# A change to a kernel

A Trainium2 kernel in raw Bass for eight cores. Each change is traced through the code before it is run; then its result is given, and at the end why.

## The inputs

From the reference program:

~~~python
D_MODEL = 1024
BATCH = 1
SEQ = 1024
DEPTH = 2
CHUNK = 64
HEAD_DIM = 64
A_HEADS = 8
A_LEFT_CHUNKS = 8
A_MAX_REL = 256
B_Q_HEADS = 8
B_KV_HEADS = 2
B_GROUP = B_Q_HEADS // B_KV_HEADS
B_WINDOW = 128
B_LEFT_CHUNKS = B_WINDOW // CHUNK - 1
ROPE_THETA = 10000.0
RMS_EPS = 1e-6
WIDTH_A = A_HEADS * HEAD_DIM
WIDTH_B = B_Q_HEADS * HEAD_DIM
KV_WIDTH_B = B_KV_HEADS * HEAD_DIM
SPLITS = (WIDTH_A, WIDTH_A, WIDTH_A, WIDTH_A, WIDTH_B, KV_WIDTH_B, KV_WIDTH_B, WIDTH_B, D_MODEL, D_MODEL)
D_IN = sum(SPLITS)
kernel_name = "hybrid_chunked_relbias_swa_sink_gated_merge"
_drawn_inputs = setup_inputs
def setup_inputs(seed: int = 0) -> dict:
    key = jax.random.key(seed)
    ks = jax.random.split(key, 10)
    x = jax.random.normal(ks[0], (BATCH, SEQ, D_MODEL), jnp.float32)
    offsets = jax.random.randint(ks[1], (BATCH,), 0, 100000, dtype=jnp.int32)
    positions = offsets[:, None] + jnp.arange(SEQ, dtype=jnp.int32)[None, :]
    norm_g = 1.0 + 0.05 * jax.random.normal(ks[2], (DEPTH, D_MODEL), jnp.float32)
    w_in = jax.random.normal(ks[3], (DEPTH, D_MODEL, D_IN), jnp.float32) * D_MODEL ** -0.5
    rel_bias = 0.5 * jax.random.normal(ks[4], (DEPTH, A_HEADS, 2 * A_MAX_REL + 1), jnp.float32)
    sinks = 0.5 * jax.random.normal(ks[5], (DEPTH, B_Q_HEADS), jnp.float32)
    w_a_out = jax.random.normal(ks[6], (DEPTH, WIDTH_A, D_MODEL), jnp.float32) * WIDTH_A ** -0.5
    w_b_out = jax.random.normal(ks[7], (DEPTH, WIDTH_B, D_MODEL), jnp.float32) * WIDTH_B ** -0.5
    w_out = jax.random.normal(ks[8], (DEPTH, D_MODEL, D_MODEL), jnp.float32) * D_MODEL ** -0.5
    final_g = 1.0 + 0.05 * jax.random.normal(ks[9], (D_MODEL,), jnp.float32)
    return {"x": x, "positions": positions, "norm_g": norm_g, "w_in": w_in,
            "rel_bias": rel_bias, "sinks": sinks, "w_a_out": w_a_out,
            "w_b_out": w_b_out, "w_out": w_out, "final_g": final_g}
def setup_inputs(seed=0):
    import zlib
    import numpy as np
    out = dict(_drawn_inputs(seed))
    spreads = {}
    factors = {'norm_g': 6.359, 'sinks': 8.0}
    for name, (base, spread) in spreads.items():
        noise = np.random.default_rng([zlib.crc32(name.encode()), seed]).standard_normal(out[name].shape)
        drawn = base * np.exp(spread * noise) if base else spread * noise
        out[name] = __import__('jax').numpy.asarray(drawn.astype(out[name].dtype))
    for name, factor in factors.items():
        out[name] = (out[name] * factor).astype(out[name].dtype)
    return out
~~~

## The kernel

This version passes the check below. Parts that the changes do not touch are left out, as marked.

~~~python
from collections import namedtuple
from contextlib import ExitStack
import concourse.bass as bass
import numpy as np
from concourse import mybir
F32 = mybir.dt.float32
F32R = mybir.dt.float32r
I32 = mybir.dt.int32
ACT = mybir.ActivationFunctionType
ALU = mybir.AluOpType
CORES = 8
P = 128
DEPTH = 2
SEQ = 1024
D = 1024
CHUNK = 64
HD = 64
HEADS = 8
LEFT = {"A": 4, "B": 1}
A_MAX_REL = 256
WIDTH = HEADS * HD
KV_HEADS = 2
KVW = KV_HEADS * HD
HALF = HD // 2
# ... lines 25 to 29 left out
KC = D // P
ST = SEQ // P
HP = HEADS // 2
COL = dict(zip(("qA", "kA", "vA", "zA", "qB", "kB", "vB", "zB", "gA", "gB"),
               np.cumsum([0, WIDTH, WIDTH, WIDTH, WIDTH, WIDTH, KVW, KVW, WIDTH, D]).tolist()))
QT = ([3, 4, 5, 6, 7], [7])
KT = ([0, 1, 2, 3, 4, 5, 6, 7], [3, 4, 5, 6, 7])
KBT = ([2, 3, 4, 5, 6, 7], [6, 7])
NQ = [len(q) * P for q in QT]
NA = 3
NB = 5 * P
HT = ([3, 4, 5, 6, 7, 0, 1, 2], [3, 4, 5, 6, 7])
HT0 = (0, len(HT[0]))
ROOTS = [(0, [3], 1), (0, [4], 2), (0, [5], 3), (0, [6, 7], 5), (0, [0, 1, 2], 8),
         (1, [3, 4, 5], 26), (1, [6, 7], 28), (2, [7], 32)]
ROOT1 = 5
SW = (LEFT["A"] + 1) * P
TW = 2 * A_MAX_REL + 1
EXT = SW + P - 1
# ... lines 49 to 54 left out
    units = []
    for l in range(DEPTH):
        i = 0
        for which in "AB":
# ... lines 59 to 66 left out
OF_LAYER = [[t for t in UNITS if t.l == l] for l in range(DEPTH)]
END = [OF_LAYER[l][-1].g + 1 for l in range(DEPTH)]
FIRST_B = [[t for t in OF_LAYER[l] if t.which == "B"][0].i for l in range(DEPTH)]
# ... lines 70 to 74 left out
BLOCKS = [[("vA", 0), ("vA", 1), ("kA", 0), ("qA", 0), ("kA", 1), ("qA", 1), ("kA", 2), ("qA", 2), ("vA", 2), ("vA", 3),
# ... lines 76 to 82 left out
NW = len(BLOCKS[0])
W = {(l, *b): l * NW + i for l in range(DEPTH) for i, b in enumerate(BLOCKS[l])}
def block_id(n):
    kind, i = BLOCKS[n // NW][n % NW]
# ... lines 87 to 102 left out
PIECES, PN = [], {}
def add_piece(l, kind, a, b, blocks, tiles):
    PN[l, kind, a, b] = len(PIECES)
# ... lines 106 to 108 left out
    return [add_piece(l, "V", half, t, [("vA", 2 * half), ("vA", 2 * half + 1)], [t]) for t in tiles]
# ... lines 110 to 115 left out
def qb_pieces(l, half):
    tiles = ([3, 4], [5, 6], [7]) if l == 0 else ([7],)
    return [add_piece(l, "QB", half, i, [("qB", 2 * half), ("qB", 2 * half + 1)], ts) for i, ts in enumerate(tiles)]
# ... lines 119 to 132 left out
V_FIRST = [v_pieces(0, 0, HT[0]), None]
# ... lines 134 to 143 left out
V_FIRST[1] = [n for t in HT[1] for half in range(2) for n in v_pieces(1, half, [t])]
QA = [add_piece(1, "QA", half, 0, [("qA", 2 * half), ("qA", 2 * half + 1)], [7]) for half in range(2)]
# ... lines 146 to 160 left out
LAG_T, LAG_V, LAG_Y = 2, 3, 4
# ... lines 162 to 169 left out
for x in PIECES:
    if x.n in ENDS:
        latest[x.l] = OUT_AT[x.n] = max(latest[x.l], ENDS[x.n] + (x.kind in STAGED))
def rank(kinds):
    no, out = 0, {}
    for x in PIECES:
        if x.kind in kinds:
# ... lines 177 to 183 stand in the diff
    return [x.n for x in PIECES if x.l == l and x.kind in STAGED and ENDS.get(x.n) == s]
def out_at(l, s):
    return [x.n for x in PIECES if x.l == l and OUT_AT.get(x.n) == s]
FIRST_USE, LAST_PIECE = {}, {}
for x in PIECES:
# ... lines 189 to 222 left out
O_UNITS = ([(c, t) for c in range(4) for t in ([3, 4, 5], [6, 7])], [(c, [7]) for c in range(4)])
def last_unit(l, b):
    which, p = "AB"[b // HP], b % HP
# ... lines 226 to 231 left out
def build(nc, x, positions, norm_g, weights, rel_bias, sinks, final_g, rope_freq, pad, out):
    ctx = ExitStack()
    with ctx:
        base = (nc.sbuf_base + 1023) // 1024 * 1024 - 512
        def at(name, shape, dt, kb):
            return nc.alloc_sbuf_tensor_at(name, shape, dt, offset=base + int(kb * 1024))
        def sem(name):
            return ctx.enter_context(nc.semaphore(name))
        def wait(eng, s, value):
            if value > 0:
                eng.wait_ge(s, value)
# ... lines 243 to 249 left out
        xt = at("xt", [P, ST, D], F32, 156)
        xr = at("xr", [P, NB // P, D], F32, 136)
        xs7 = at("xs7", [P, D], F32, 108)
        junk = [at("junk0", [P, 2, D], F32, 128), at("junk1", [P, 2, 256], F32, 60), at("junk2", [P, 2, 256], F32, 102)]
        table = at("table", [DEPTH * HEADS, TW], F32, 136)
# ... lines 255 to 271 stand in the diff
        rc = [at("rc0", [P, 512], F32, 156), at("rc1", [P, 256], F32, 100)]
        rs = [at("rs0", [P, 512], F32, 158), at("rs1", [P, 256], F32, 186.5)]
        ya = at("ya", [P, HP, NB], F32, 178)
        yb = at("yb", [P, HP, NB], F32, 88)
        z_act = [at(f"z_act{i}", [P, NB], F32, 170 + 2.5 * i) for i in range(2)]
        yg = [[at("yg_hi", [P, KC, NB], F32R, 136), at("yg_lo", [P, KC, NB], F32R, 156)],
              None]
        mg = [[at("mg0_hi", [P, KC, NB], F32R, 40), at("mg0_lo", [P, KC, NB], F32R, 88)],
# ... lines 280 to 287 left out
        pad_bc = at("pad_bc", [P, SEQ], F32R, 196)
# ... lines 289 to 294 left out
        ones = at("ones", [P, P], F32R, 205.5)
# ... lines 296 to 309 left out
        acc = ctx.enter_context(nc.psum_tensor("acc", [P, 8, 512], F32))
        ext_dram = nc.dram_tensor("ext_dram", [DEPTH * HEADS, EXT + 1], F32, kind="Internal").ap()
# ... lines 312 to 314 left out
        x_in = [sem(f"x_in{m}") for m in range(ST)]
        x_res = [sem(f"x_res{m}") for m in range(ST)]
# ... lines 317 to 354 left out
        def used(n):
# ... lines 356 to 358 left out
            kind, b = BLOCKS[l][i]
# ... lines 360 to 374 left out
        def bank(n):
            return acc[:, 5 + n % 3, :]
        def turned(n):
            return bank(n).rearrange("p (b s) -> p b s", b=2)
        def rows_of(u):
            return slice(u * HD, u * HD + HD)
        def s_of(t):
            return s_buf[t.l][t.i % len(s_buf[t.l])]
        def s_pair(t):
            return s_of(t)[:, 0:528].rearrange("p (u c) -> p u c", u=2)
# ... lines 385 to 391 stand in the diff
            return acc[:, 2 + g % 2, :]
        def y_place(t, u):
            cols = slice((t.m - QT[t.l][0]) * P, (t.m - QT[t.l][0] + 1) * P)
            if t.l == 1:
                return y1[rows_of(u), t.p + (HP if t.which == "B" else 0), :]
            return (ya if t.which == "A" else yb)[rows_of(u), t.p, cols]
# ... lines 398 to 405 left out
        def v_piece(t, m):
            return PN[t.l, "V", t.p // 2, m]
        def k_cols(x):
            if x.l == 1:
                return slice(320 * x.b, 320 * x.b + 320)
            return slice(0, NA * P) if x.b == 0 else slice(NA * P + 320 * (x.b - 1), NA * P + 320 * x.b)
        def k_moving(x):
            return [h[:, :, :] for h in hTa] if x.l == 0 and x.b == 0 else h_cols(x.b - (x.l == 0))
        def k_buffer(x):
            return k_st[x.l][x.a % 2 if x.l == 0 else x.a]
# ... lines 416 to 421 left out
        GA, BA, GB, BB = [acc[:, 2 * i:2 * i + 2, 0:320] for i in (0, 1, 3, 2)]
# ... lines 423 to 428 left out
        def last_of_pair(l, which, p):
            return [t for t in UNITS if (t.l, t.which, t.p) == (l, which, p)][-1]
        block = ctx.enter_context(nc.Block())
        @block.sync
        def _(sp):
            x_v = x.rearrange("(m p) c -> p m c", p=P)
            def load(n):
                if FORMER[n] is not None:
                    sp.wait_ge(*used(FORMER[n]))
                elif n >= OUT1:
                    sp.wait_ge(av_done, OF_LAYER[1][FIRST_B[1]].g)
# ... lines 440 to 442 left out
                elif n >= 18:
                    sp.wait_ge(av_done, OF_LAYER[0][FIRST_B[0]].g)
# ... lines 445 to 449 left out
            def load_bias(h):
                sp.wait_ge(bias_out[0 if h < BIAS_BUFS else 1 if h < HEADS else 2], 16)
                sp.dma_start(bias[h % BIAS_BUFS][:, :], bias_dram[h]).then_inc(bias_in[h % BIAS_BUFS], 16)
            def bias_rows(i, first, end):
                src = bass.AP(ext_dram.tensor, first * (EXT + 1) + P - 1, [[EXT + 1, end - first], [-1, P], [1, SW]])
                sp.dma_start(bias_dram[first:end], src).then_inc(bias_out[i], 16)
# ... lines 456 to 465 left out
            sp.dma_start(nsink, sinks.to_broadcast([P, DEPTH * HEADS])).then_inc(sinks_in, 16)
# ... lines 467 to 480 left out
            def steps(l):
                for s in range(STEP0[l], STEPS[l]):
# ... lines 483 to 488 left out
                    for h in range(l * HEADS + BIAS_BUFS, (l + 1) * HEADS):
                        former = last_of_head(h - BIAS_BUFS)
                        if former.i == s:
                            sp.wait_ge(mx_done, former.g + 1)
                            load_bias(h)
            steps(0)
            for n in range(LATE0, NW - 2):
                load(n)
                if n == LATE0 + 8:
                    sp.wait_ge(yg_l, 2 * HP)
# ... lines 499 to 508 left out
            sp.wait_ge(qk_done, END[1])
# ... lines 510 to 512 left out
            for half in range(2):
                sp.wait_ge(fin_y, half + 1)
# ... lines 515 to 518 left out
        def _(pool):
# ... lines 520 to 525 left out
            def split_hi(n):
                if hi_engine(n) == "pool":
                    raw, hi, _ = w_parts(n)
                    pool.wait_ge(*landed(n))
                    pool.tensor_scalar(hi, raw, 1.0, 1.0, ALU.mult, ALU.mult).then_inc(hi_pool, 1)
            def split_lo(n):
                if lo_engine(n) == "pool":
                    raw, hi, lo = w_parts(n)
                    pool.wait_ge(*hi_done(n))
                    pool.tensor_tensor(lo, raw, hi.bitcast(F32), ALU.subtract).then_inc(lo_pool, 1)
# ... lines 536 to 564 left out
            def sinks_of(t):
                former = t.g - len(s_buf[t.l])
                if t.i >= len(s_buf[t.l]):
                    pool.wait_ge(tr_done, GROUP0[former + 1])
# ... lines 569 to 590 left out
            def steps(l):
                units = OF_LAYER[l]
# ... lines 593 to 615 left out
        def _(pe):
            def mm3(dst, stat, mov, first, last):
                pe.matmul(dst, stat[0], mov[0], start=first, stop=False)
                pe.matmul(dst, stat[0], mov[1], start=False, stop=False)
                return pe.matmul(dst, stat[1], mov[0], start=False, stop=last)
            def h_transposes(l, i):
                pe.wait_ge(xs_done, HT0[l] + i + 1)
                if i >= 2:
                    pe.wait_ge(ht_lo, HT0[l] + i - 1)
                elif l == 1:
                    pe.wait_ge(x_new, 5 + i)
                t = HT[l][i]
                src = xs7[:, :] if l == 1 and t == QT[1][0] else x_tile(l, t)
# ... lines 629 to 642 stand in the diff
                    pe.wait_ge(g2_out, G2_NO[m])
            def piece(n, first, end):
                x = PIECES[n]
                if first == 0:
                    for w in x.blocks:
# ... lines 648 to 651 left out
                for c in range(first, end):
                    j, k = divmod(c, KC)
                    if x.tiles[0] is None:
                        mov = k_moving(x) if x.kind == "K" else h_cols(x.b)
                        mm = mm3(bank(n)[:, 0:mov[0].shape[2]], w_one(x.blocks[0], k), [v[:, k, :] for v in mov],
                                 k == 0, k == KC - 1)
                    elif whole(x.blocks[0]):
                        mm = pe.matmul(bank(n)[:, 0:256], h7[:, k, :], whole_pair(x.blocks[0], k), start=k == 0, stop=k == KC - 1)
                    else:
# ... lines 661 to 663 left out
                        mm = mm3(bank(n)[:, 256 * j:256 * j + 256], [v[:, k, :] for v in h_rows(t)],
                                 w_pair(x.blocks[0], k), k == 0, k == KC - 1)
                if end == KC * len(x.tiles):
                    mm.then_inc(pj_done, 1)
            def turn(n):
# ... lines 669 to 671 left out
                for cb in range(wide // P):
                    for j in range(len(x.tiles)):
                        mm = pe.transpose(turned(n)[:, cb, j * P:j * P + P],
                                          rc[x.l][:, j * wide + cb * P:j * wide + cb * P + P], ident[:, :])
                mm.then_inc(rt_ps, 1)
            def qk(t):
                if t.g == END[0]:
                    pe.wait_ge(ht_lo, HT0[1] + len(HT[1]))
                    pe.wait_ge(h7_set, 1)
                if t.i == 0 and t.l == 0:
                    pe.wait_ge(masks_set, MASK_STEPS)
# ... lines 683 to 697 stand in the diff
                        if a < own:
                            end = min(b, own)
                            pe.matmul(scores_psum(t)[:, a:end], ones[:, :], pad_bc[:, t.keys[0] * P + a:t.keys[0] * P + end],
                                      start=False, stop=False)
                        mm = pe.matmul(dst, q[:, 1, :], k[:, k0 + a:k0 + b], start=False, stop=True)
                    mm.then_inc(qk_done, 1)
                    return
# ... lines 705 to 715 stand in the diff
                                       start=part == 0, stop=part == 1)
                mm.then_inc(qk_done, 1)
            def tr(t):
                pe.wait_ge(pr_done, t.g + 1)
                for i, (first, k) in enumerate(parts_of(t)):
                    g = GROUP0[t.g] + i
                    wait(pe, pl_done, g - 1)
                    if t.which == "A":
                        for j in range(k):
                            a = (first + j) * P
                            mm = pe.transpose(tr_bank(g)[:, j * P:j * P + P], s_of(t)[:, a:a + P], ident[:, :])
                    else:
                        for j in range(2):
                            for u in range(2):
                                mm = pe.transpose(tr_bank(g)[:, (2 * j + u) * P:(2 * j + u + 1) * P],
                                                  s_pair(t)[:, u, j * P:j * P + P], ident[:, :])
# ... lines 732 to 737 stand in the diff
                    for j, m in enumerate(t.keys):
                        v = v_tile(t.l, t.p // 2, m)[:, t.p % 2, 2 * t.u:2 * t.u + 2, :].rearrange("p i c -> p (i c)")
                        mm = pe.matmul(acc[:, 4, 0:256], v, pt[t.g % 2][:, j, :, :], start=j == 0,
                                       stop=j == len(t.keys) - 1)
                else:
                    for u in range(2):
                        for j, m in enumerate(t.keys):
                            v = vb_st[t.l][:, m - KBT[t.l][0], t.p // 2, 1 - u:3 - u, :].rearrange("p i c -> p (i c)")
                            mm = pe.matmul(acc[:, 4, 256 * u:256 * u + 256], v, ptb[t.g % 2][:, j, :, u, :],
                                           start=j == 0, stop=j == 1)
                mm.then_inc(av_done, 1)
            def steps(l):
                units = OF_LAYER[l]
# ... lines 751 to 761 left out
            def gates_and_branches():
                pe.wait_ge(mx_done, END[0])
                pe.wait_ge(pl_done, GROUP0[END[0]])
                pe.wait_ge(pj_out, max(v for n, v in OUT_NO.items() if PIECES[n].l == 0))
                for i in range(KC):
                    for br, name in enumerate(("gA", "gB")):
                        n = W[0, name, i]
                        pe.wait_ge(*split_done(n))
                        wait(pe, sig_done, 2 * (i - 1) + br + 1)
                        for h in range(2):
                            mov = h_cols(h)
                            for k in range(KC):
                                mm = mm3((GA, GB)[br][:, h, :], w_one(n, k), [v[:, k, :] for v in mov], k == 0, k == KC - 1)
                        mm.then_inc(g_done, 1)
                    n = W[0, "ab", i]
                    pe.wait_ge(*split_done(n))
                    if i == 0:
                        pe.wait_ge(y_done, END[0])
                        pe.wait_ge(yg_l, 2 * HP)
                    for br in range(2):
                        wait(pe, mm_done, 3 * (i - 1) + br + 1)
                        for h in range(2):
                            for k in range(4):
                                mov = [v[:, 4 * br + k, 320 * h:320 * h + 320] for v in yg[0]]
                                mm = mm3((BA, BB)[br][:, h, :], w_one(n, 4 * br + k), mov, k == 0, k == 3)
                        mm.then_inc(yo_done, 1)
            def out_products():
                for f, (c, tiles) in enumerate(O_UNITS[0]):
# ... lines 790 to 796 left out
                    for j, t in enumerate(tiles):
                        rows = slice((t - NA) * P, (t - NA + 1) * P)
                        for k in range(KC):
                            if f == 0 and j == 0:
                                pe.wait_ge(mg_l, k + 1)
                            mm = mm3(o_psum(0, f)[:, 256 * j:256 * j + 256], [v[:, k, rows] for v in mg[0]], w_pair(n, k),
                                     k == 0, k == KC - 1)
                    mm.then_inc(o_done, 1)
# ... lines 805 to 818 left out
            for i in range(len(HT[1])):
                for half in range(2):
                    piece(V_FIRST[1][2 * i + half], 0, KC)
                if i + 2 < len(HT[1]):
                    h_transposes(1, i + 2)
# ... lines 824 to 830 stand in the diff
                if c >= 2:
                    pe.wait_ge(mg_h, KC + c - 1)
                for i in range(2):
                    mm = pe.transpose(merge_psum(c)[:, i * P:i * P + P], merged_row[:, 2 * c + i, :], ident[:, :])
                mm.then_inc(mt_ps, 1)
            def out_row(f, chunks):
# ... lines 837 to 842 left out
                for k in chunks:
                    pe.wait_ge(mg_h, KC + k // 2 + 1)
                    mm = pe.matmul(o_psum(1, f)[:, 0:256], mg[1][:, k, :], whole_pair(n, k), start=k == 0, stop=k == KC - 1)
                return mm
            for c, br in BRANCH_ORDER:
# ... lines 848 to 850 left out
                pe.wait_ge(zy_done, 2 * HP + 4 * br + 4)
                if c >= 2:
                    pe.wait_ge(mm_done, 3 * (KC + c - 2) + br + 1)
                for k in range(4):
                    mm = pe.matmul(branch_psum(c, br), y1[:, 4 * br + k, :], whole_pair(n, 4 * br + k), start=k == 0, stop=k == 3)
                mm.then_inc(yo_done, 1)
# ... lines 857 to 865 left out
        def _(act):
            copy = ACT.Copy
            n_squares = [0]
            def squares(l, t, c0, cols, part):
                wait(act, sq_done, n_squares[0] - 1)
# ... lines 871 to 873 left out
            def root(i):
                l, tiles, _ = ROOTS[i]
# ... lines 876 to 878 left out
            def split_hi(n):
                if hi_engine(n) == "act":
                    raw, hi, _ = w_parts(n)
                    act.wait_ge(*landed(n))
                    act.activation(hi, raw, copy).then_inc(hi_act, 1)
            def h_hi(l, i):
                t, no = HT[l][i], HT0[l] + i
                act.wait_ge(ht_ps, no + 1)
                act.activation(h_rows(t)[0], flat(i % 2).rearrange("p (k s) -> p k s", k=KC), copy).then_inc(ht_hi, 1)
            def evac_hi(n):
                x, ps = PIECES[n], bank(n)
                if x.kind in STAGED:
# ... lines 891 to 897 stand in the diff
                        act.wait_ge(av_done, last_of_pair(0, "A", 1).g + 1)
                    src = ps[:, 0:256].rearrange("p (j u c) -> p j u c", j=2, u=2)
                    ins = act.activation(v_tile(x.l, x.a, x.tiles[0])[:, :, 0:4:3, :], src, copy)
                elif x.kind == "K":
                    if x.l == 0 and x.a >= 2:
                        act.wait_ge(qk_done, last_of_pair(0, "A", x.a - 2).g + 1)
                    cols = k_cols(x)
                    for u in range(2):
                        ins = act.activation(k_buffer(x)[u][rows_of(u), cols], ps[rows_of(u), 0:cols.stop - cols.start], copy)
# ... lines 907 to 914 left out
                elif x.kind == "KV":
                    w = len(x.tiles) * P
                    cols = slice((x.tiles[0] - KBT[x.l][0]) * P, (x.tiles[0] - KBT[x.l][0]) * P + w)
                    for u in range(2):
                        src = ps[rows_of(u), 0:w]
                        act.activation(kb_st[x.l][rows_of(u), u, u, cols], src, copy)
                        ins = act.activation(kb_st[x.l][rows_of(1 - u), u, 1 - u, cols], src, copy)
                elif x.kind == "QB":
                    if x.l == 0:
                        act.wait_ge(qk_done, last_of_pair(0, "A", 2 + x.a).g + 1)
                    w = len(x.tiles) * P
# ... lines 926 to 936 stand in the diff
                        act.wait_ge(qk_done, OF_LAYER[0][FIRST_B[0]].g)
                    else:
                        act.wait_ge(zy_done, b - 1)
                    ins = act.activation(z_act[b % 2][:, 320 * half:320 * half + 320], ps[:, 0:320], ACT.Tanh, scale=0.5)
                ins.then_inc(pj_hi, 1)
            def z2_out_of(n):
                f = PIECES[n].a
                act.wait_ge(rt_ps, STAGE_NO[n])
                act.activation(z_row[:, 2 * f:2 * f + 2, :], turned(n)[:, :, 0:P], copy, scale=0.5).then_inc(z2_out, 1)
            def g2_out_of(n):
                x = PIECES[n]
                act.wait_ge(pj_done, n + 1)
                act.activation(gate_row[x.a][:, 2 * x.b:2 * x.b + 2, :],
                               bank(n)[:, 0:256].rearrange("p (k s) -> p k s", k=2), ACT.Tanh, scale=0.5).then_inc(g2_out, 1)
            def staged_hi(n):
                x = PIECES[n]
                if x.kind == "KV":
# ... lines 954 to 960 stand in the diff
                    act.activation(rc[1][:, :], bank(n)[:, 0:256], ACT.Tanh, scale=0.5).then_inc(z2_tanh, 1)
            def exps(t):
                i = t.g % 8
                act.wait_ge(mx_done, t.g + 1)
                if t.which == "A":
                    s = s_of(t)[:, 0:len(t.keys) * P]
                    act.activation(s, s, ACT.Exp, bias=nmax[:, i, 0:1], scale=-1.0,
                                   accum_out=esum[:, i, 0:1]).then_inc(ex_done, 1)
                    return
                for u in range(2):
                    s = s_pair(t)[:, u, 0:2 * P + 1]
# ... lines 972 to 977 stand in the diff
                    act.wait_ge(tr_done, g + 1)
                    if t.which == "A":
                        dst, src = pt[t.g % 2][:, first:first + k, 0, :], tr_bank(g)[:, 0:k * P].rearrange("p (n c) -> p n c", c=P)
                    else:
                        dst, src = ptb[t.g % 2][:, :, 0, :, :], tr_bank(g).rearrange("p (j u c) -> p j u c", j=2, u=2)
                    act.activation(dst, src, copy).then_inc(ph_done, 1)
            def y_out(t):
# ... lines 985 to 991 stand in the diff
                act.activation(yg[0][0][:, b, :], y_block(0, b), copy, scale=0.5).then_inc(yg_h, 1)
            def steps(l):
                units = OF_LAYER[l]
                for s in range(STEP0[l], STEPS[l]):
                    if 0 <= s < len(units):
                        exps(units[s])
                    for n in out_at(l, s):
                        {"Z2": z2_out_of, "G2": g2_out_of}.get(PIECES[n].kind, evac_hi)(n)
# ... lines 1000 to 1033 left out
            act.wait_ge(y_done, END[0])
            for b in range(2 * HP):
                gated_hi(b)
            for i in range(KC):
                for br in range(2):
                    act.wait_ge(g_done, 2 * i + br + 1)
                    wait(act, mm_done, 3 * (i - 1) + (1 if br == 0 else 3))
                    act.activation(halves(gate[br][:, :]), (GA, GB)[br], ACT.Tanh, scale=0.5).then_inc(sig_done, 1)
                act.wait_ge(mm_done, 3 * i + 3)
                act.activation(mg[0][0][:, i, :], merged[i % 2][:, :], copy, scale=0.5).then_inc(mg_h, 1)
# ... lines 1044 to 1073 left out
        def _(dve):
# ... lines 1075 to 1113 left out
            def inverse_root(i):
                l, tiles, sq = ROOTS[i]
# ... lines 1116 to 1130 left out
            def over_rms(l, i):
                t = HT[l][i]
                dst = xs7[:, :] if l == 1 and t == QT[1][0] else x_tile(l, t)
                dve.scalar_tensor_tensor(out=dst, in0=x_tile(l, t), scalar=rstd[:, l, t:t + 1], in1=norm_row[l][:, :],
                                         op0=ALU.mult, op1=ALU.mult).then_inc(xs_done, 1)
            def h_lo(l, i):
                hi, lo = h_rows(HT[l][i])
                dve.wait_ge(ht_hi, HT0[l] + i + 1)
                dve.tensor_tensor(lo, flat(i % 2).rearrange("p (k s) -> p k s", k=KC), hi.bitcast(F32),
                                  ALU.subtract).then_inc(ht_lo, 1)
            def split_lo(n):
                if lo_engine(n) == "dve":
                    raw, hi, lo = w_parts(n)
                    dve.wait_ge(*hi_done(n))
                    dve.tensor_tensor(lo, raw, hi.bitcast(F32), ALU.subtract).then_inc(lo_dve, 1)
            def evac_lo(n):
                x, ps = PIECES[n], bank(n)
                dve.wait_ge(pj_hi, OUT_NO[n])
                if x.kind == "V":
                    v = v_tile(x.l, x.a, x.tiles[0])
                    ins = dve.tensor_tensor(v[:, :, 1:3, :], ps[:, 0:256].rearrange("p (j u c) -> p j u c", j=2, u=2),
                                            v[:, :, 0:4:3, :].bitcast(F32), ALU.subtract)
                elif x.kind == "K":
                    cols = k_cols(x)
                    for u in range(2):
                        k = k_buffer(x)[u]
                        ins = dve.tensor_tensor(k[rows_of(1 - u), cols], ps[rows_of(u), 0:cols.stop - cols.start],
                                                k[rows_of(u), cols].bitcast(F32), ALU.subtract)
                elif x.kind == "Q":
                    cols = slice(320 * x.b, 320 * x.b + 320)
                    for u in range(2):
                        q, src = q_st[0][x.a % 2][u], ps[rows_of(u), 0:320]
                        hi = q[rows_of(u), 0, cols].bitcast(F32)
                        dve.tensor_tensor(q[rows_of(u), 1, cols], src, hi, ALU.subtract)
                        ins = dve.tensor_tensor(q[rows_of(1 - u), 0, cols], src, hi, ALU.subtract)
                elif x.kind == "KV":
                    w = len(x.tiles) * P
                    cols = slice((x.tiles[0] - KBT[x.l][0]) * P, (x.tiles[0] - KBT[x.l][0]) * P + w)
                    for u in range(2):
                        src, hi = ps[rows_of(u), 0:w], kb_st[x.l][rows_of(u), u, u, cols].bitcast(F32)
                        dve.tensor_tensor(kb_st[x.l][rows_of(u), u, 1 - u, cols], src, hi, ALU.subtract)
                        ins = dve.tensor_tensor(kb_st[x.l][rows_of(1 - u), u, u, cols], src, hi, ALU.subtract)
                elif x.kind == "QB":
                    w = len(x.tiles) * P
                    c0 = (x.tiles[0] - QT[x.l][0]) * P
                    for u in range(2):
# ... lines 1177 to 1188 stand in the diff
                ins.then_inc(pj_out, 1)
            def rope(n):
                x = PIECES[n]
                nt, wide, t0 = len(x.tiles), 4 if x.kind == "KV" else 8, x.tiles[0]
                ps = bank(n).rearrange("p (m g c) -> p m g c", m=2, c=HALF)[:, 0:nt, 0:wide, :]
                dve.wait_ge(pj_done, n + 1)
                wait(dve, rt_ps, STAGE_NO[n] - 1)
                both = [v[x.l][:, 0:nt * wide * HALF] for v in (rc, rs)]
                for dst, tb in zip(both, (cos_t, sin_t)):
                    dve.tensor_tensor(dst.rearrange("p (m g c) -> p m g c", m=nt, c=HALF), ps,
                                      tb[:, t0:t0 + nt, :].unsqueeze(2).to_broadcast([P, nt, wide, HALF]),
# ... lines 1200 to 1205 stand in the diff
                        dve.tensor_tensor(v[:, :, :, i, :], src, v[:, :, :, 1, :].bitcast(F32), ALU.subtract)
                dve.wait_ge(rope_m, 2 * ROPE_NO[n])
                c4, s4 = [v.rearrange("p (g t c) -> p g t c", t=2, c=HALF) for v in both]
                dve.tensor_tensor(c4[:, :, 0, :], c4[:, :, 0, :], s4[:, :, 1, :], ALU.subtract)
                dve.tensor_tensor(c4[:, :, 1, :], c4[:, :, 1, :], s4[:, :, 0, :], ALU.add).then_inc(rope_o, 1)
            def staged(n):
                x = PIECES[n]
                if x.kind in ("KV", "QB"):
# ... lines 1214 to 1222 left out
            def maxes(t):
                i = t.g % 8
                if t.i >= len(s_buf[t.l]):
                    dve.wait_ge(tr_done, GROUP0[t.g - len(s_buf[t.l]) + 1])
                dve.wait_ge(qk_done, t.g + 1)
                if t.which == "A":
                    w = len(t.keys) * P
                    dve.wait_ge(bias_set, head(t) + 1)
                    dve.tensor_tensor_reduce(s_of(t)[:, 0:w], scores_psum(t), bias[head(t) % BIAS_BUFS][:, SW - w:SW],
                                             -SCALE, 3e38, ALU.add, ALU.min, nmax[:, i, 0:1]).then_inc(mx_done, 1)
                    return
                dve.wait_ge(sk_done, sum(a.which == "B" for a in UNITS[:t.g + 1]))
                mi = t.m - NA
                for u in range(2):
                    s = s_pair(t)[:, u, :]
                    ins = dve.tensor_tensor_reduce(s[:, 0:2 * P].rearrange("p (n c) -> p n c", n=2),
                                                   scores_psum(t)[:, u, :].rearrange("p (n c) -> p n c", n=2),
                                                   mask_b[:, mi:6:5 - mi, :], -SCALE, s[:, 2 * P:2 * P + 1],
                                                   ALU.add, ALU.min, nmax[:, i, u:u + 1])
                ins.then_inc(mx_done, 1)
            def recips(t):
                i = t.g % 8
                heads = slice(0, 1 if t.which == "A" else 2)
# ... lines 1246 to 1253 stand in the diff
                        src = tr_bank(g)[:, 0:k * P].rearrange("p (n c) -> p n c", c=P)
                    else:
                        hi, lo = [ptb[t.g % 2][:, :, part, :, :] for part in range(2)]
                        src = tr_bank(g).rearrange("p (j u c) -> p j u c", j=2, u=2)
                    dve.tensor_tensor(lo, src, hi.bitcast(F32), ALU.subtract).then_inc(pl_done, 1)
            def y_add(t, part):
                if part == 0:
                    dve.wait_ge(y_half, t.g + 1)
                else:
                    dve.wait_ge(y_mid, t.g + 1)
                for u in [t.u] if t.which == "A" else range(2):
                    c0 = (0 if t.which == "A" else 256 * u) + P * part
                    y = y_place(t, u)
                    ins = dve.tensor_tensor(y, acc[rows_of(u), 4, c0:c0 + P], y, ALU.add)
                ins.then_inc((y_mid, y_done)[part], 1)
            def gating(l, b):
                which, p = "AB"[b // HP], b % HP
                if l == 0:
# ... lines 1272 to 1278 stand in the diff
                hi, lo = [v[:, b, :] for v in yg[0]]
                dve.wait_ge(yg_h, b + 1)
                dve.scalar_tensor_tensor(out=lo, in0=y_block(0, b), scalar=0.5, in1=hi.bitcast(F32),
                                         op0=ALU.mult, op1=ALU.subtract).then_inc(yg_l, 1)
            def steps(l):
# ... lines 1284 to 1292 stand in the diff
                        y_add(units[s - LAG_Y], 0)
                    if 0 <= s < len(units):
                        recips(units[s])
                    if l == 0 and old:
                        y_add(units[s - LAG_Y], 1)
                    for n in out_at(l, s):
                        if n in OUT_NO:
                            evac_lo(n)
# ... lines 1301 to 1306 left out
                    if l == 0 and 0 <= s < TAB_STEPS:
                        wait(dve, tab, s)
# ... lines 1309 to 1335 left out
            dve.wait_ge(zy_done, 2 * HP)
            for b in range(2 * HP):
                gated_lo(b)
            for i in range(KC):
                m = merged[i % 2][:, :]
                for br in range(2):
                    dve.wait_ge(sig_done, 2 * i + br + 1)
                    dve.wait_ge(yo_done, 2 * i + br + 1)
                    if br == 0:
                        wait(dve, mg_h, i - 1)
# ... lines 1346 to 1350 left out
                dve.scalar_tensor_tensor(out=mg[0][1][:, i, :], in0=m, scalar=0.5, in1=mg[0][0][:, i, :].bitcast(F32),
                                         op0=ALU.mult, op1=ALU.subtract).then_inc(mg_l, 1)
            def residual(f):
                c, tiles = O_UNITS[0][f]
# ... lines 1355 to 1370 left out
            h_lo(1, 0)
            inverse_root(ROOT1 + 1)
            over_rms(1, 3)
            h_lo(1, 1)
# ... lines 1375 to 1382 stand in the diff
                    dve.tensor_copy(h7[:, :, :], flat((i + 2) % 2).rearrange("p (k s) -> p k s", k=KC)).then_inc(h7_set, 1)
            steps(1)
            dve.wait_ge(g2_out, len(G2))
            for c in range(4):
                cols = slice(2 * c, 2 * c + 2)
# ... lines 1388 to 1436 left out
~~~

## The check

Each version is built for the chip and then run in the instruction-level simulator with its race detector on. The run must end, and the outputs must be finite and agree with the reference within bounds. A version can fail by a data race, a semaphore race, a deadlock, NaN or inf, wrong values, a read of memory that it has not written, or a refusal by the build. The simulator fills memory that was never written with NaN and refuses most reads of bytes that still belong to an earlier tile.

## Change 1, to the kernel above

~~~diff
--- before.py
+++ after.py
@@ -177,7 +177,8 @@
             no += 1
             out[x.n] = no
     return out
-OUT_NO = rank(("V", "K", "Q", "KV", "QB", "QA", "Z"))
+HI_NO = rank(("V", "K", "Q", "KV", "QB", "QA", "Z"))
+OUT_NO = {n: i for n, i in HI_NO.items() if PIECES[n].l == 0}
 STAGE_NO, ROPE_NO = rank(STAGED), rank(("KV", "QB"))
 KV_NO, G2_NO, Z2_NO = rank(("KV",)), rank(("G2",)), rank(("Z2",))
 def staged_at(l, s):
@@ -255,17 +256,19 @@
         ext = at("ext", [DEPTH * HEADS, EXT], F32, 141)
         norm_row = [at("norm_row0", [P, D], F32, 96), at("norm_row1", [P, D], F32, 182)]
         k_st = [[[at(f"k0{q}{u}", [P, SEQ], F32R, (128, 160)[q] + 4 * u) for u in range(2)] for q in range(2)],
-                [[at(f"k1{q}{u}", [P, NB], F32R, 40 + 5 * q + 2.5 * u) for u in range(2)] for q in range(HP)]]
+                [at(f"k1{q}", [P, NB], F32, 40 + 2.5 * q) for q in range(HP)]]
         q_st = [[[at(f"q0{q}{u}", [P, 2, NB], F32R, (136, 168)[q] + 5 * u) for u in range(2)] for q in range(2)]]
-        q1_st = at("q1_st", [P, HEADS, 2, P], F32R, 144)
-        v_st = [at("v_st0", [P, ST, 2, 4, HD], F32R, 80), at("v_st1", [P, NB // P, HP, 4, HD], F32R, 156)]
+        q1_st = at("q1_st", [P, HP, P], F32, 144)
+        v_st = [at("v_st0", [P, ST, 2, 4, HD], F32R, 80), at("v_st1", [P, NB // P, HEADS, HD], F32, 156)]
         v_late = at("v_late", [P, NA, 2, 4, HD], F32R, 96)
         qb_st = [[at(f"qb0{i}", [P, 4, NB], F32R, (136, 160)[i]) for i in range(2)],
-                 [at(f"qb1{i}", [P, 4, P], F32R, 60 + 2 * i) for i in range(2)]]
-        kb_st = [at("kb0", [P, KV_HEADS, 2, 6 * P], F32R, 40), at("kb1", [P, KV_HEADS, 2, 2 * P], F32R, 96)]
-        vb_st = [at("vb0", [P, 6, KV_HEADS, 3, HD], F32R, 52), at("vb1", [P, 2, KV_HEADS, 3, HD], F32R, 183.5)]
+                 [at(f"qb1{i}", [P, 2, P], F32, 60 + 2 * i) for i in range(2)]]
+        kb_st = [at("kb0", [P, KV_HEADS, 2, 6 * P], F32R, 40), at("kb1", [P, KV_HEADS, 2 * P], F32, 96)]
+        vb_st = [at("vb0", [P, 6, KV_HEADS, 3, HD], F32R, 52), at("vb1", [P, 2, KV_HEADS, HD], F32, 183.5)]
         pt = [at(f"pt{i}", [P, 5, 2, P], F32R, 102 + 5 * i) for i in range(2)]
         ptb = [at(f"ptb{i}", [P, 2, 2, 2, P], F32R, 102 + 5 * i) for i in range(2)]
+        pt1 = [at(f"pt1{i}", [P, 5, P], F32, 102 + 5 * i) for i in range(2)]
+        ptb1 = [at(f"ptb1{i}", [P, 2, 2, P], F32, 102 + 5 * i) for i in range(2)]
         s_buf = [[at(f"s0{i}", [P, SW], F32, 146 + 2.5 * i) for i in range(4)],
                  [at(f"s1{i}", [P, SW], F32, 176 + 2.5 * i) for i in range(3)]]
         bias = [at(f"bias{i}", [P, SW], F32, 188 + 2.5 * i) for i in range(BIAS_BUFS)]
@@ -385,7 +388,7 @@
         def scores_psum(t):
             if t.which == "A":
                 return flat(0)[:, P:P + len(t.keys) * P]
-            return acc[:, t.i % 2, :].rearrange("p (u c) -> p u c", u=2)
+            return acc[:, 0:2, 0:2 * P] if t.l == 1 else acc[:, t.i % 2, :].rearrange("p (u c) -> p u c", u=2)
         def head(t):
             return t.l * HEADS + 2 * t.p + t.u
         def tr_bank(g):
@@ -629,14 +632,16 @@
                 for k in range(KC):
                     mm = pe.transpose(flat(i % 2)[:, k * P:k * P + P], src[:, k * P:k * P + P], ident[:, :])
                 mm.then_inc(ht_ps, 1)
+            def out_of_bank(n):
+                pe.wait_ge(*((pj_out, OUT_NO[n]) if n in OUT_NO else (pj_hi, HI_NO[n])))
             def bank_free(n):
                 x, m = PIECES[n], n - 3
                 if m < 0:
                     return
                 if PIECES[m].l != x.l:
                     pe.wait_ge(x_new, 7 if n % 3 == 0 else 8)
-                elif m in OUT_NO:
-                    pe.wait_ge(pj_out, OUT_NO[m])
+                elif m in HI_NO:
+                    out_of_bank(m)
                 elif m in Z2_NO:
                     pe.wait_ge(z2_out, Z2_NO[m])
                 else:
@@ -683,15 +688,21 @@
                     pe.wait_ge(ht_lo, len(HT[0]))
                 if t.which == "A":
                     if t.m == QT[t.l][0] and t.u == 0:
-                        pe.wait_ge(pj_out, OUT_NO[PN[0, "Q", t.p, 1]] if t.l == 0 else
-                                   max(OUT_NO[PN[1, "QA", t.p // 2, 0]], OUT_NO[PN[1, "K", t.p, 1]]))
+                        for n in [PN[0, "Q", t.p, 1]] if t.l == 0 else [PN[1, "QA", t.p // 2, 0], PN[1, "K", t.p, 1]]:
+                            out_of_bank(n)
                     wait(pe, mx_done, t.g)
-                    if t.l == 0:
-                        q = q_st[0][t.p % 2][t.u][:, :, (t.m - NA) * P:(t.m - NA + 1) * P]
-                        k = k_st[0][t.p % 2][t.u]
-                    else:
-                        q, k = q1_st[:, 2 * t.p + t.u], k_st[1][t.p][t.u]
                     own, k0 = (len(t.keys) - 1) * P, (t.keys[0] - KT[t.l][0]) * P
+                    if t.l == 1:
+                        q, k = q1_st[rows_of(t.u), t.p, :], k_st[1][t.p][rows_of(t.u), :]
+                        for a, b in ((0, 384), (384, own + P)):
+                            pe.matmul(scores_psum(t)[:, a:b], q, k[:, a:b], start=True, stop=False)
+                            end = min(b, own)
+                            mm = pe.matmul(scores_psum(t)[:, a:end], ones[:, :],
+                                           pad_bc[:, t.keys[0] * P + a:t.keys[0] * P + end], start=False, stop=True)
+                        mm.then_inc(qk_done, 1)
+                        return
+                    q = q_st[0][t.p % 2][t.u][:, :, (t.m - NA) * P:(t.m - NA + 1) * P]
+                    k = k_st[0][t.p % 2][t.u]
                     for a, b in ((0, 384), (384, own + P)):
                         dst = scores_psum(t)[:, a:b]
                         pe.matmul(dst, q[:, 0, :], k[:, k0 + a:k0 + b], start=True, stop=False)
@@ -705,11 +716,16 @@
                 if t.m == QT[t.l][0] and t.p % 2 == 0:
                     half = t.p // 2
                     last = PN[t.l, "QB", half, 2 if t.l == 0 else 0]
-                    pe.wait_ge(pj_out, max(OUT_NO[last], OUT_NO[PN[t.l, "KV", 0, 6]]))
-                wait(pe, mx_done, t.g if t.i == FIRST_B[t.l] else t.g - 1)
+                    out_of_bank(last)
+                    out_of_bank(PN[t.l, "KV", 0, 6])
+                wait(pe, mx_done, t.g if t.l == 1 or t.i == FIRST_B[0] else t.g - 1)
                 kv, k0 = t.p // 2, (t.keys[0] - KBT[t.l][0]) * P
                 rows = slice((t.m - QT[t.l][0]) * P, (t.m - QT[t.l][0] + 1) * P)
                 for u in range(2):
+                    if t.l == 1:
+                        mm = pe.matmul(scores_psum(t)[:, u, :], qb_st[1][t.p // 2][rows_of(u), t.p % 2, :],
+                                       kb_st[1][rows_of(u), kv, :], start=True, stop=True)
+                        continue
                     q = qb_st[t.l][t.p // 2][:, 2 * (t.p % 2) + u, rows]
                     for part in range(2):
                         mm = pe.matmul(scores_psum(t)[:, u, :], q, kb_st[t.l][:, kv, part, k0:k0 + 2 * P],
@@ -732,6 +748,21 @@
                     mm.then_inc(tr_done, 1)
             def av(t):
                 pe.wait_ge(pl_done, GROUP0[t.g + 1])
+                if t.l == 1:
+                    pe.wait_ge(y_half, t.g)
+                    if t.which == "A":
+                        for m in t.keys:
+                            out_of_bank(v_piece(t, m))
+                    for u in [t.u] if t.which == "A" else range(2):
+                        for j, m in enumerate(t.keys):
+                            if t.which == "A":
+                                v, p = v_st[1][:, m - NA, 2 * t.p + u, :], pt1[t.g % 2][:, j, :]
+                            else:
+                                v, p = vb_st[1][:, m - KBT[1][0], t.p // 2, :], ptb1[t.g % 2][:, j, u, :]
+                            c0 = 0 if t.which == "A" else 256 * u
+                            mm = pe.matmul(acc[0:HD, 4, c0:c0 + P], v, p, start=j == 0, stop=j == len(t.keys) - 1)
+                    mm.then_inc(av_done, 1)
+                    return
                 wait(pe, y_done, t.g)
                 if t.which == "A":
                     pe.wait_ge(pj_out, max(OUT_NO[v_piece(t, m)] for m in t.keys))
@@ -824,7 +855,7 @@
             steps(1)
             pe.wait_ge(mx_done, END[1])
             pe.wait_ge(pl_done, GROUP0[END[1]])
-            pe.wait_ge(y_done, END[1])
+            pe.wait_ge(y_half, END[1])
             pe.wait_ge(g2_out, len(G2))
             def merge_transposes(c):
                 pe.wait_ge(mm_done, 3 * (KC + c) + 3)
@@ -891,7 +922,19 @@
                     act.wait_ge(rt_ps, STAGE_NO[n])
                 else:
                     act.wait_ge(pj_done, n + 1)
-                if x.kind == "V":
+                if x.l == 1 and x.kind == "V":
+                    dst = v_st[1][:, x.tiles[0] - NA, 4 * x.a:4 * x.a + 4, :]
+                    ins = act.activation(dst, ps[:, 0:256].rearrange("p (h c) -> p h c", c=HD), copy)
+                elif x.l == 1 and x.kind == "K":
+                    ins = act.activation(k_buffer(x)[:, k_cols(x)], ps[:, 0:320], copy)
+                elif x.l == 1 and x.kind == "KV":
+                    for u in range(2):
+                        for kv in range(KV_HEADS):
+                            ins = act.activation(kb_st[1][rows_of(u), kv, :], ps[rows_of(kv), 0:2 * P], copy)
+                elif x.l == 1 and x.kind in ("QB", "QA"):
+                    dst = qb_st[1][x.a][:, :, :] if x.kind == "QB" else q1_st[:, 2 * x.a:2 * x.a + 2, :]
+                    ins = act.activation(dst, turned(n)[:, :, 0:P], copy)
+                elif x.kind == "V":
                     if x.l == 0 and x.a == 1 and x.tiles[0] < NA:
                         act.wait_ge(tab_act, 2)
                     elif x.l == 0 and x.a == 1:
@@ -926,11 +969,6 @@
                     c0 = (x.tiles[0] - QT[x.l][0]) * P
                     for u in range(2):
                         ins = act.activation(qb_st[x.l][x.a][rows_of(u), u:4:2, c0:c0 + w], turned(n)[rows_of(u), :, 0:w], copy)
-                elif x.kind == "QA":
-                    for u in range(2):
-                        h, src = slice(4 * x.a + u, 4 * x.a + 4, 2), turned(n)[rows_of(u), :, 0:P]
-                        act.activation(q1_st[rows_of(u), h, 0, :], src, copy)
-                        ins = act.activation(q1_st[rows_of(1 - u), h, 1, :], src, copy)
                 else:
                     b, half = x.a, x.b
                     if b < 2:
@@ -954,7 +992,8 @@
                     act.wait_ge(rope_m, 2 * ROPE_NO[n])
                     t0 = x.tiles[0] - KBT[x.l][0]
                     src = bank(n).rearrange("p (m i c) -> p m i c", m=2, c=HD)[:, :, 2:4, :]
-                    act.activation(vb_st[x.l][:, t0:t0 + 2, :, 1, :], src, copy).then_inc(vb_hi, 1)
+                    v = vb_st[x.l][:, t0:t0 + 2]
+                    act.activation(v if x.l == 1 else v[:, :, :, 1, :], src, copy).then_inc(vb_hi, 1)
                 elif x.kind == "Z2":
                     act.wait_ge(pj_done, n + 1)
                     act.wait_ge(rt_ps, STAGE_NO[n] - 1)
@@ -972,6 +1011,8 @@
                     ins = act.activation(s, s, ACT.Exp, bias=nmax[:, i, u:u + 1], scale=-1.0, accum_out=esum[:, i, u:u + 1])
                 ins.then_inc(ex_done, 1)
             def p_hi(t):
+                if t.l == 1:
+                    return
                 wait(act, av_done, t.g - 1)
                 for i, (first, k) in enumerate(parts_of(t)):
                     g = GROUP0[t.g] + i
@@ -985,7 +1026,8 @@
                 act.wait_ge(av_done, t.g + 1)
                 for u in [t.u] if t.which == "A" else range(2):
                     c0 = 0 if t.which == "A" else 256 * u
-                    ins = act.activation(y_place(t, u), acc[rows_of(1 - u), 4, c0:c0 + P], copy)
+                    src = rows_of(1 - u) if t.l == 0 else slice(0, HD)
+                    ins = act.activation(y_place(t, u), acc[src, 4, c0:c0 + P], copy)
                 ins.then_inc(y_half, 1)
             def gated_hi(b):
                 act.wait_ge(zy_done, b + 1)
@@ -1177,12 +1219,6 @@
                         q = qb_st[x.l][x.a]
                         ins = dve.tensor_tensor(q[rows_of(1 - u), u:4:2, c0:c0 + w], turned(n)[rows_of(u), :, 0:w],
                                                 q[rows_of(u), u:4:2, c0:c0 + w].bitcast(F32), ALU.subtract)
-                elif x.kind == "QA":
-                    for u in range(2):
-                        h, src = slice(4 * x.a + u, 4 * x.a + 4, 2), turned(n)[rows_of(u), :, 0:P]
-                        hi = q1_st[rows_of(u), h, 0, :].bitcast(F32)
-                        dve.tensor_tensor(q1_st[rows_of(u), h, 1, :], src, hi, ALU.subtract)
-                        ins = dve.tensor_tensor(q1_st[rows_of(1 - u), h, 0, :], src, hi, ALU.subtract)
                 else:
                     z = z_act[x.a % 2][:, 320 * x.b:320 * x.b + 320]
                     ins = dve.scalar_tensor_tensor(out=z, in0=z, scalar=1.0, in1=ps[:, 0:320], op0=ALU.add, op1=ALU.mult)
@@ -1200,6 +1236,7 @@
                                       ALU.mult).then_inc(rope_m, 1)
                 if x.kind == "KV":
                     dve.wait_ge(vb_hi, KV_NO[n])
+                if x.kind == "KV" and x.l == 0:
                     v = vb_st[x.l][:, t0 - KBT[x.l][0]:t0 - KBT[x.l][0] + 2]
                     src = bank(n).rearrange("p (m i c) -> p m i c", m=2, c=HD)[:, :, 2:4, :]
                     for i in (0, 2):
@@ -1246,8 +1283,18 @@
                 dve.wait_ge(ex_done, t.g + 1)
                 dve.reciprocal(rinv[:, i, heads], esum[:, i, heads]).then_inc(ri_done, 1)
             def p_lo(t):
+                if t.l == 1:
+                    wait(dve, av_done, t.g - 1)
                 for i, (first, k) in enumerate(parts_of(t)):
                     g = GROUP0[t.g] + i
+                    if t.l == 1:
+                        dve.wait_ge(tr_done, g + 1)
+                        if t.which == "A":
+                            dst, src = pt1[t.g % 2][:, first:first + k, :], tr_bank(g)[:, 0:k * P].rearrange("p (n c) -> p n c", c=P)
+                        else:
+                            dst, src = ptb1[t.g % 2][:, :, :, :], tr_bank(g).rearrange("p (j u c) -> p j u c", j=2, u=2)
+                        dve.tensor_copy(dst, src).then_inc(pl_done, 1)
+                        continue
                     dve.wait_ge(ph_done, g + 1)
                     if t.which == "A":
                         hi, lo = [pt[t.g % 2][:, first:first + k, part, :] for part in range(2)]
@@ -1272,7 +1319,7 @@
                     dve.wait_ge(pj_out, OUT_NO[PN[0, "Z", b, 1]])
                 else:
                     dve.wait_ge(z2_out, b // 2 + 1)
-                dve.wait_ge(y_done, last_of_pair(l, which, p).g + 1)
+                dve.wait_ge(y_done if l == 0 else y_half, last_of_pair(l, which, p).g + 1)
                 y = y_block(l, b)
                 dve.tensor_tensor(y, y, z_act[b % 2][:, :] if l == 0 else z_row[:, b, :], ALU.mult).then_inc(zy_done, 1)
             def gated_lo(b):
@@ -1284,9 +1331,6 @@
                 units = OF_LAYER[l]
                 for s in range(STEP0[l], STEPS[l]):
                     old = 0 <= s - LAG_Y < len(units)
-                    if l == 1 and old:
-                        y_add(units[s - LAG_Y], 0)
-                        y_add(units[s - LAG_Y], 1)
                     if 0 <= s < len(units):
                         maxes(units[s])
                     if l == 0 and old:
@@ -1375,8 +1419,6 @@
             for i in range(len(HT[1])):
                 if i == 1:
                     over_rms(1, 4)
-                for half in range(2):
-                    evac_lo(V_FIRST[1][2 * i + half])
                 if i + 2 < len(HT[1]):
                     h_lo(1, i + 2)
                 if HT[1][min(i + 2, len(HT[1]) - 1)] == QT[1][0] and i + 2 < len(HT[1]):
~~~

### Trace

1. Hunks in order.
- `HI_NO` ranks all evacuated pieces but Z2 and G2; `OUT_NO` keeps layer 0 only.
- Layer-1 buffers become plain F32: `k_st[1]`, `q1_st`, `v_st[1]`, `qb_st[1]`, `kb_st[1]`, `vb_st[1]`; new `pt1`, `ptb1` at 102 and 107.
- `scores_psum` for layer-1 B: banks 0 and 1, 256 columns each.
- PE: `out_of_bank`, `bank_free`, `qk`, `av`, and the end wait on `y_half`.
- ACT: `evac_hi`, `staged_hi`, `p_hi`, `y_out`.
- DVE: QA's lo pass goes, the rope V split is layer 0 only, `p_lo` copies, gating waits on `y_half`, layer-1 `y_add` and the V_FIRST `evac_lo` go.

2. Counts. Is `OUT_NO` a prefix of `HI_NO`? `bank_free` has one layer change, `PIECES[m].l != x.l`, and V_FIRST[1] is made after layer 0's pieces, so layer 0 holds ranks 1..n. `evac_lo` in `steps` is guarded by `if n in OUT_NO`. In layer 1 `pj_out` rests, and every printed layer-1 wait goes through `out_of_bank` to `pj_hi`. `gates_and_branches` already takes the maximum over `l == 0`. Only lines left out could hold another waiter.

3. Space and overlap. `k_st[1]`: 640*4 = 2.5 KiB each, 40 to 50. `v_st[1]`: 5*8*64*4 = 10 KiB, 156 to 166, half the former size. `q1_st`: 2 KiB, 144 to 146. `pt1[0]` spans 102 to 104.5 and `pt1[1]` 107 to 109.5; the latter lies over `xs7` (108 to 112). Does DVE overwrite `xs7` while PE still transposes it? `p_lo` waits `tr_done`, raised by a later PE matmul, and the Trainium skill's TensorE page states that matmuls complete in program order. `vb1` at 183.5 lies inside `norm_row1` (182 to 186); ACT writes it after `rope_m`, which follows DVE's `over_rms` reads on its own queue.

4. Layer-1 A scores. m = 7, keys 3..7, own = 512, k0 = 0. `flat(0)[:, 128:768]`: part (0, 384) is bank 0 columns 128..511; part (384, 640) is bank 1 columns 0..255. The first takes q·k with start, then pad over 0:384. The second takes q·k over 384:640, then pad over 384:512 only. Columns 512:640 get no `stop=True`. Does that leave a wrong value? Per the skill's PSUM page, last_mm has no observable effect, and the written bits for the pad columns were set by the q·k matmul, so pad adds. The own tile gets no pad, as in the old code. The stop on the pad also falls in the same bank.

5. Operands of those matmuls. q is `q1_st[rows_of(u), p, :]`, [64, 128]; k is `k_st[1][p][rows_of(u), a:b]`, the same partitions, both F32; ones and `pad_bc` are both F32R. Each instruction is uniform. Rows 64..127 form row tile 64. Could two row tiles write one bank together? A units: every qk waits `mx_done >= t.g`, so the previous unit's scores have been read. Pad uses all rows, overlapping the q·k tile, on the in-order matmul stream.

6. B scores. u = 0 uses row tile 0 into bank 0, u = 1 row tile 64 into bank 1. Different banks, which is what the row-tile rule asks for. Banks are now shared by consecutive units, and the wait is raised from g-1 to g. Can that wait deadlock? Unit s needs maxes(s-1), which DVE issues in step s-1 near its start and which needs tr of unit s-4, older on PE. No cycle there. Shapes: `kb_st[1][rows_of(u), kv, :]` is [64, 256], psum slice [128, 256].

7. Producers. V: dst heads 4a..4a+3, src 256 columns as four 64s; `av` reads `2*t.p + u`, half p//2: matches. K: 128 rows hold heads 2p and 2p+1, columns 320*b for b = 0, 1 fill 640. KV: for u and kv, `ps[rows_of(kv), 0:256]` goes to rows u, so both row halves hold both kv heads; p//2 is the kv of heads 2p+u with four in a group. QB and QA: `turned(n)[:, :, 0:P]`, [128, 2, 128], chunk cb is pair 2a+cb; `t.p % 2` or `t.p` selects it. `vb_st[1][:, 0:2]` is [P, 2, 2, 64], the same shape as its source. Every byte later read is written.

8. `vb` visibility. ACT writes it and raises `vb_hi`; DVE waits `vb_hi` before `rope_o`, the turn follows, then `rt_ps`, evac and `pj_hi`. PE waits `pj_hi` for KV before B scores. DVE no longer reads that bank after `vb_hi`, so the ACT read, begun after `rope_m`, has no DVE partner.

9. Probabilities. `p_lo` waits `av_done >= g-1`, so unit g-2 has left `pt1[g % 2]`, and the same wait serves the A-to-B change of shape. tr waits `pl_done >= g-1` for its bank, and `pl_done` still rises once per group. Layout: transposes place (2j+u)*128; `ptb1[:, j, u, :]` reads that order. ACT's `exps` writes s only after `mx_done`, whose maxes waited `tr_done`.

10. `av`. Output `acc[0:64, 4, c0:c0+128]`, stationary [128, 64], moving [128, 128]. It waits `y_half >= g`, so `y_out(g-1)` is done with bank 4. For the first layer-1 unit layer 0's `y_add` also reads bank 4; `gates_and_branches` earlier waits `y_done >= END[0]`. `y_out` reads partitions 0..63, where both heads now land, and writes `rows_of(u)` of y1. For B the second start, at column 256, clears bits after the first group is complete, not data.

11. Removed `y_add`. Previously y was the sum of three products; now one full product, copied once, so nothing is missing. Gating waits `y_half >= last.g + 1`, after ACT's write. Could this stop? Formerly DVE took `y_add(s-4)` before maxes(s), and `exps(s)` opens ACT's step s, so `y_out(s-4)` had to finish by step s-1; that still meets the new waits.

12. V_FIRST without `evac_lo`: `h_lo(1, i+2)` still waits `ht_hi`, and `bank_free` waits `pj_hi`, the only reader's count. The end wait on `y_half` at END[1] covers bank 4's last reader.

13. Forecast: no printed access lacks its order, and the values stay at least as exact. The riskiest new access is the row-tile score pair, closed by separate banks and `wait(pe, mx_done, t.g if t.l == 1 ...)`. The expected result is a pass; the remaining risk is in omitted waiters on `pj_out`, `ph_done` or `y_done`.

Verdict before the run: it passes the check (chance of passing: 77 in 100).

### Result

The version passed the check. It also gave the right result on a Trainium2 chip.

## Why change 1 passed

A near version failed with a data race:

~~~text
PsumBankConflict: PSUM bank conflict (core 0): PE WRITE(acc) and the earlier PE WRITE(acc) both use PSUM bank 0, partitions 0-31, and nothing orders them: the earlier instruction is PE instruction #4888 and engine PE is only synchronized with PE instructions through #4867. PSUM collision: two Tensor Engine matmuls from different row tiles (stationary operands at SBUF partitions 0 and 64, tiling mode 64x128) write the same PSUM bank quadrant (partitions 0-127 and 0-127) without ordering. The PE array runs different row tiles of one tiling mode concurrently; on trn2 this is NRT error 1004 (PSUM_COLLISION) at 4 or more fp32 columns per matmul and silently wrong sums at 1-2 columns.
[cut]
~~~

From that version to this one:

~~~diff
--- before.py
+++ after.py
@@ -389,5 +389,5 @@
             if t.which == "A":
                 return flat(0)[:, P:P + len(t.keys) * P]
-            return acc[:, t.i % 2, :].rearrange("p (u c) -> p u c", u=2)
+            return acc[:, 0:2, 0:2 * P] if t.l == 1 else acc[:, t.i % 2, :].rearrange("p (u c) -> p u c", u=2)
         def head(t):
             return t.l * HEADS + 2 * t.p + t.u
@@ -719,5 +719,5 @@
                     out_of_bank(last)
                     out_of_bank(PN[t.l, "KV", 0, 6])
-                wait(pe, mx_done, t.g if t.i == FIRST_B[t.l] else t.g - 1)
+                wait(pe, mx_done, t.g if t.l == 1 or t.i == FIRST_B[0] else t.g - 1)
                 kv, k0 = t.p // 2, (t.keys[0] - KBT[t.l][0]) * P
                 rows = slice((t.m - QT[t.l][0]) * P, (t.m - QT[t.l][0] + 1) * P)
~~~

The change gives layer 1 64-row stationary operands: `qb_st[1][t.p // 2][rows_of(u), t.p % 2, :]` starts at SBUF partition 0 for u = 0 and 64 for u = 1. The deciding rule is in the PSUM skill page and in the message: unordered matmuls from different row tiles of one tiling mode may not write one bank and quadrant.

The near version used `acc[:, t.i % 2, :]`, split into two 256-column halves of one bank, so both heads of a B unit wrote the same bank. Its message names bank 0, operands at 0 and 64, and mode 64x128; the pair is likely the two heads of one even `t.i` B unit. Issue order did not count as ordering.

Here `acc[:, 0:2, 0:2 * P]` puts u = 0 in bank 0 and u = 1 in bank 1. Every layer-1 unit now uses both banks, so `t.g if t.l == 1` makes PE wait until the previous unit's scores are read. The first B unit waited for `t.g` in the near version too, and that wait orders the last, tile-64 A unit before B's u = 0 in bank 0. Keeping the bank edit with the old g - 1 wait is not run. A units alternate row tiles too, but each passes `wait(pe, mx_done, t.g)` first. Layer 0 kept the one-bank split safely because its stationary operands span all 128 rows. The chip also gave the right result.

The trace in hindsight. The forecast was right. Step 6 decided it: u = 0 goes to bank 0, u = 1 to bank 1, with the wait raised from g - 1 to g; step 5 closed the A units by `mx_done`. Step 2 leans on the left-out making of the layer-0 pieces for the rank prefix. Step 11 infers where ACT issues `y_out` from the old order, since those lines are left out. The pass settles, for this run, the doubts about omitted waiters on `pj_out`, `ph_done` and `y_done`, and about a deadlock from the stricter wait.

To carry over. When a matmul's stationary operand shrinks from 128 rows to 64-row halves, check that matmuls of one tiling mode starting at partitions 0 and 64 write different PSUM banks or quadrants, or have a wait or an explicit drain between them. If the banks move, recheck how far back the wait that frees them must reach.
